# A change to a kernel

A Trainium2 kernel in Tile for eight cores. Each change is traced through the code before it is run; then its result is given, and at the end why.

## The reference

~~~python
import math
import jax, jax.numpy as jnp
from jax import lax
import numpy as np
D_MODEL = 1024
BATCH = 1
SEQ = 2048
DEPTH = 1
HEAD_DIM = 64
A_Q_HEADS = 8
A_KV_HEADS = 2
A_GROUP = A_Q_HEADS // A_KV_HEADS
B_HEADS = 4
B_V_DIM = 2 * HEAD_DIM
A_Q = A_Q_HEADS * HEAD_DIM
A_KV = A_KV_HEADS * HEAD_DIM
B_QK = B_HEADS * 2 * HEAD_DIM
B_V = B_HEADS * B_V_DIM
MIX_WIDTH = A_Q + B_V
IN_WIDTH = A_Q + 2 * A_KV + 2 * B_QK + B_V
D_FF = 4 * D_MODEL
GRID_W = 64
ROPE_THETA = 10000.0
REL_BUCKETS = 32
REL_MAX_DIST = 128
Q_BLOCK = 128
EPS = 1e-6
kernel_name = "hymba_style_gqa_diffattn_encoder_layer"
def rmsnorm(x, g):
    xf = x.astype(jnp.float32)
    y = xf * lax.rsqrt(jnp.mean(xf * xf, axis=-1, keepdims=True) + EPS)
    return (y * g.astype(jnp.float32)).astype(x.dtype)
def axial_rope_tables(seq_len, dtype):
    rows = seq_len // GRID_W
    row = jnp.broadcast_to(jnp.arange(rows)[:, None], (rows, GRID_W)).reshape(-1).astype(jnp.float32)
    col = jnp.broadcast_to(jnp.arange(GRID_W)[None, :], (rows, GRID_W)).reshape(-1).astype(jnp.float32)
    half = HEAD_DIM // 2
    inv_freq = 1.0 / (ROPE_THETA ** (jnp.arange(0, half, 2, dtype=jnp.float32) / half))
    ang_r = row[:, None] * inv_freq[None, :]
    ang_c = col[:, None] * inv_freq[None, :]
    return tuple(t.astype(dtype) for t in (jnp.cos(ang_r), jnp.sin(ang_r), jnp.cos(ang_c), jnp.sin(ang_c)))
def rope_rotate(x, cos, sin):
    x1, x2 = jnp.split(x, 2, axis=-1)
    c = cos[None, :, None, :]
    s = sin[None, :, None, :]
    return jnp.concatenate([x1 * c - x2 * s, x2 * c + x1 * s], axis=-1)
def apply_axial_rope(x, tables):
    cr, sr, cc, sc = tables
    xr, xc = jnp.split(x, 2, axis=-1)
    return jnp.concatenate([rope_rotate(xr, cr, sr), rope_rotate(xc, cc, sc)], axis=-1)
def t5_bucket(rel):
    nb = REL_BUCKETS // 2
    max_exact = nb // 2
    ret = (rel > 0).astype(jnp.int32) * nb
    n = jnp.abs(rel)
    nf = jnp.maximum(n, 1).astype(jnp.float32)
    large = max_exact + (jnp.log(nf / max_exact) / math.log(REL_MAX_DIST / max_exact) * (nb - max_exact)).astype(jnp.int32)
    large = jnp.minimum(large, nb - 1)
    return ret + jnp.where(n < max_exact, n, large)
def gqa_axial_attention(q, k, v):
    B, S = q.shape[0], q.shape[1]
    nblk = S // Q_BLOCK
    scale = HEAD_DIM ** -0.5
    qb = q.reshape(B, nblk, Q_BLOCK, A_KV_HEADS, A_GROUP, HEAD_DIM).transpose(1, 0, 3, 4, 2, 5)
    kt = k.transpose(0, 2, 1, 3)
    vt = v.transpose(0, 2, 1, 3)
    def block(qblk):
        s = jnp.einsum('bkgqd,bksd->bkgqs', qblk, kt).astype(jnp.float32) * scale
        p = jax.nn.softmax(s, axis=-1)
        return jnp.einsum('bkgqs,bksd->bkgqd', p.astype(vt.dtype), vt)
    o = lax.map(block, qb)
    return o.transpose(1, 0, 4, 2, 3, 5).reshape(B, S, A_Q)
def differential_attention(q, k, v, lam, rel_bias):
    B, S = q.shape[0], q.shape[1]
    nblk = S // Q_BLOCK
    scale = HEAD_DIM ** -0.5
    qb = q.reshape(B, nblk, Q_BLOCK, B_HEADS, 2, HEAD_DIM).transpose(1, 0, 3, 4, 2, 5)
    kt = k.transpose(0, 2, 3, 1, 4)
    vt = v.transpose(0, 2, 1, 3)
    starts = jnp.arange(nblk, dtype=jnp.int32) * Q_BLOCK
    k_pos = jnp.arange(S, dtype=jnp.int32)
    lam32 = lam.astype(jnp.float32)
    def block(args):
        qblk, start = args
        q_pos = start + jnp.arange(Q_BLOCK, dtype=jnp.int32)
        bucket = t5_bucket(k_pos[None, :] - q_pos[:, None])
        bias = rel_bias[bucket].astype(jnp.float32).transpose(2, 0, 1)
        s = jnp.einsum('bhcqd,bhcsd->bhcqs', qblk, kt).astype(jnp.float32) * scale + bias[None, :, None]
        p = jax.nn.softmax(s, axis=-1)
        attn = p[:, :, 0] - lam32 * p[:, :, 1]
        return jnp.einsum('bhqs,bhse->bhqe', attn.astype(vt.dtype), vt)
    o = lax.map(block, (qb, starts))
    return o.transpose(1, 0, 3, 2, 4).reshape(B, S, B_HEADS, B_V_DIM)
def setup_float32(seed: int = 0) -> dict:
    key = jax.random.key(0)
    ks = jax.random.split(key, 20)
    f32 = jnp.float32
    nrm = lambda k, shape, s: jax.random.normal(k, shape, f32) * s
    return {
        "x": nrm(ks[0], (BATCH, SEQ, D_MODEL), 1.0),
        "attn_norm_g": 1.0 + nrm(ks[1], (DEPTH, D_MODEL), 0.05),
        "w_in": nrm(ks[2], (DEPTH, D_MODEL, IN_WIDTH), D_MODEL ** -0.5),
        "a_q_norm_g": 1.0 + nrm(ks[3], (DEPTH, HEAD_DIM), 0.05),
        "a_k_norm_g": 1.0 + nrm(ks[4], (DEPTH, HEAD_DIM), 0.05),
        "b_q_norm_g": 1.0 + nrm(ks[5], (DEPTH, HEAD_DIM), 0.05),
        "b_k_norm_g": 1.0 + nrm(ks[6], (DEPTH, HEAD_DIM), 0.05),
        "lambda_q1": nrm(ks[7], (DEPTH, HEAD_DIM), 0.1),
        "lambda_k1": nrm(ks[8], (DEPTH, HEAD_DIM), 0.1),
        "lambda_q2": nrm(ks[9], (DEPTH, HEAD_DIM), 0.1),
        "lambda_k2": nrm(ks[10], (DEPTH, HEAD_DIM), 0.1),
        "b_subln_g": 1.0 + nrm(ks[11], (DEPTH, B_V_DIM), 0.05),
        "rel_bias": nrm(ks[12], (REL_BUCKETS, B_HEADS), 0.5),
        "w_out": nrm(ks[13], (DEPTH, MIX_WIDTH, D_MODEL), MIX_WIDTH ** -0.5),
        "mlp_norm_g": 1.0 + nrm(ks[14], (DEPTH, D_MODEL), 0.05),
        "w_up": nrm(ks[15], (DEPTH, D_MODEL, D_FF), D_MODEL ** -0.5),
        "w_down": nrm(ks[16], (DEPTH, D_FF, D_MODEL), D_FF ** -0.5),
    }
def reference_float32(x, attn_norm_g, w_in, a_q_norm_g, a_k_norm_g, b_q_norm_g, b_k_norm_g,
              lambda_q1, lambda_k1, lambda_q2, lambda_k2, b_subln_g, rel_bias,
              w_out, mlp_norm_g, w_up, w_down):
    B, S, _ = x.shape
    rope_tables = axial_rope_tables(S, x.dtype)
    split_pts = np.cumsum([A_Q, A_KV, A_KV, B_QK, B_QK])[:].tolist()
    for l in range(DEPTH):
        h = rmsnorm(x, attn_norm_g[l])
        proj = jnp.einsum('bsd,de->bse', h, w_in[l])
        qa, ka, va, qb, kb, vb = jnp.split(proj, split_pts, axis=-1)
        qa = rmsnorm(qa.reshape(B, S, A_Q_HEADS, HEAD_DIM), a_q_norm_g[l])
        ka = rmsnorm(ka.reshape(B, S, A_KV_HEADS, HEAD_DIM), a_k_norm_g[l])
        qa = apply_axial_rope(qa, rope_tables).reshape(B, S, A_KV_HEADS, A_GROUP, HEAD_DIM)
        ka = apply_axial_rope(ka, rope_tables)
        va = va.reshape(B, S, A_KV_HEADS, HEAD_DIM)
        out_a = gqa_axial_attention(qa, ka, va)
        lambda_init = 0.8 - 0.6 * math.exp(-0.3 * l)
        lam = (jnp.exp(jnp.sum(lambda_q1[l].astype(jnp.float32) * lambda_k1[l].astype(jnp.float32)))
               - jnp.exp(jnp.sum(lambda_q2[l].astype(jnp.float32) * lambda_k2[l].astype(jnp.float32)))
               + lambda_init)
        qb = rmsnorm(qb.reshape(B, S, B_HEADS, 2, HEAD_DIM), b_q_norm_g[l])
        kb = rmsnorm(kb.reshape(B, S, B_HEADS, 2, HEAD_DIM), b_k_norm_g[l])
        vb = vb.reshape(B, S, B_HEADS, B_V_DIM)
        ob = differential_attention(qb, kb, vb, lam, rel_bias)
        out_b = (rmsnorm(ob, b_subln_g[l]) * (1.0 - lambda_init)).reshape(B, S, B_V)
        mixed = jnp.concatenate([out_a, out_b], axis=-1)
        x = x + jnp.einsum('bse,ed->bsd', mixed, w_out[l])
        h = rmsnorm(x, mlp_norm_g[l])
        u = jnp.einsum('bsd,df->bsf', h, w_up[l])
        u = jnp.square(jax.nn.relu(u))
        x = x + jnp.einsum('bsf,fd->bsd', u, w_down[l])
    return x
_drawn_inputs = setup_float32
def setup_float32(seed=0):
    import zlib
    import numpy as np
    out = dict(_drawn_inputs(seed))
    spreads = {}
    factors = {'a_q_norm_g': 8.0,
     'a_k_norm_g': 8.0,
     'lambda_k1': 23.44,
     'lambda_q2': 31.866,
     'lambda_k2': 53.156,
     'lambda_q1': 8.0}
    for name, (base, spread) in spreads.items():
        noise = np.random.default_rng([zlib.crc32(name.encode()), seed]).standard_normal(out[name].shape)
        drawn = base * np.exp(spread * noise) if base else spread * noise
        out[name] = __import__('jax').numpy.asarray(drawn.astype(out[name].dtype))
    for name, factor in factors.items():
        out[name] = (out[name] * factor).astype(out[name].dtype)
    return out
def setup_inputs():
    return {k: jnp.asarray(v).astype(jnp.bfloat16) for k, v in setup_float32(0).items()}
def reference(**inputs):
    out = reference_float32(**{k: v.astype(jnp.float32) for k, v in inputs.items()})
    return jax.tree.map(lambda v: v.astype(jnp.bfloat16), out)
~~~

## The kernel

This version passes the check below. Parts that the changes do not touch are left out, as marked.

~~~python
import math
from contextlib import ExitStack
import numpy as np
import ml_dtypes
import concourse.bass as bass
from concourse import mybir
F32 = mybir.dt.float32
BF = mybir.dt.bfloat16
FH = mybir.dt.float16
ACT = mybir.ActivationFunctionType
ALU = mybir.AluOpType
AX = mybir.AxisListType
EPS = 1e-6
LAMBDA_INIT = 0.8 - 0.6 * math.exp(0.0)
GROUPS = [list(range(8))]
LAG = 5
FIRST = 1
def input_shard_spec():
    return {"x": (None, ("core_a", "core_b", "hbm"), None)}
def _rope_tables():
    half = 32
    inv = (1.0 / (np.float32(10000.0) ** (np.arange(0, half, 2, dtype=np.float32) / np.float32(half)))).astype(np.float32)
    pos = np.arange(2048)
    ar = (pos // 64).astype(np.float32)[:, None] * inv[None, :]
    ac = (pos % 64).astype(np.float32)[:, None] * inv[None, :]
    cr, sr, cc, sc = np.cos(ar), np.sin(ar), np.cos(ac), np.sin(ac)
    c = np.concatenate([cr, cr, cc, cc], axis=1)
    s = np.concatenate([-sr, sr, -sc, sc], axis=1)
    return np.concatenate([c, s], axis=1).astype(np.float32)
def _bucket(rel):
    n = np.abs(rel)
    edges = np.array([12, 16, 23, 32, 46, 64, 91])
    large = 8 + (n[..., None] >= edges).sum(-1)
    return (rel > 0) * 16 + np.where(n < 8, n, np.minimum(large, 15))
# ... lines 35 to 50 left out
def _far_tables():
    t = np.zeros((8, 32, 2304), np.float32)
    for r in range(8):
        t[r, _bucket(np.arange(2304) - 256 * r - 255), np.arange(2304)] = 1.0
    return t.reshape(256, 2304).astype(ml_dtypes.bfloat16)
def _consts():
    c = np.zeros((128, 256), np.float32)
    c[:, 0:128] = np.eye(128)
    c[:, 128:256] = np.eye(128)[::-1]
    return c.astype(ml_dtypes.bfloat16)
def kernel(tc, ins, outs):
    nc = tc.nc
    out = outs[0]
    E_ = mybir.EngineType
    PE = E_.PE
# ... lines 66 to 71 left out
    onef_d = nc.inline_tensor(_far_tables(), name="bias_onehot_all")
    wf_d = nc.dram_tensor("bias_line_all", [4, 2304], BF)
    krow = np.zeros((2, 2, 2048), np.float16)
    krow[0, 0], krow[1, 1] = 64.0, 64.0
    krow_d = nc.inline_tensor(krow.reshape(2, 4096), name="k_rows")
    w_d = nc.dram_tensor("bias_line", [4, 1024], BF)
    es = ExitStack()
    P0 = es.enter_context(tc.sbuf_pool(name="P0", bufs=1))
    Ws = ExitStack()
    W = Ws.enter_context(tc.sbuf_pool(name="W", bufs=1, side="right"))
    KVs = ExitStack()
    KV = KVs.enter_context(tc.sbuf_pool(name="KV", bufs=1))
    INs = ExitStack()
    TM = INs.enter_context(tc.sbuf_pool(name="TM", bufs=1, side="right"))
    IN = INs.enter_context(tc.sbuf_pool(name="IN", bufs=1, side="right"))
    PS = es.enter_context(tc.psum_pool(name="PS", bufs=3))
    def b2(name, dt=F32):
        return PS.tile([128, 2, 512] if dt == F32 else [128, 2, 1024], dt, name=name, tag="b2")
    def po(name, dt=F32):
        return PS.tile([128, 2, 512] if dt == F32 else [128, 2, 1024], dt, name=name, tag="o", bufs=1)
    warm = P0.tile([128, 1], F32, name="warm")
    nc.vector.memset(warm[:], 1.0)
    wz = P0.tile([128, 512], BF, name="wz")
    nc.vector.memset(wz[:], 0.0)
    wps = b2("ps_warm")
    def warm_pe(n):
        for _ in range(n):
            nc.tensor.matmul(wps[:, 0, 0:96], lhsT=wz[:, 0:128], rhs=wz[:, 0:96], start=True, stop=True)
    qaug = KV.tile([128, 8, 256], FH, name="qaug")
    kaug = KV.tile([128, 2, 8, 256], FH, name="kaug")
    nc.vector.memset(kaug[64:128], 0.0)
    nc.vector.memset(qaug[64:128], 0.0)
    x_sb = P0.tile([128, 2, 1024], BF, name="x_sb")
    xv = ins["x"][0].rearrange("(t p) d -> p t d", p=128)
    w_in = ins["w_in"][0].rearrange("(c p) n -> p c n", p=128)
    cons = P0.tile([128, 256], BF, name="cons")
    w_kb, w_vb, w_qb = {}, {}, {}
    w_qb[1] = IN.tile([128, 8, 256], BF, name="w_qb1")
    gT = IN.tile([16, 128], BF, name="gT")
    w_kva = IN.tile([128, 8, 256], BF, name="w_kva")
    w_qa = IN.tile([128, 8, 512], BF, name="w_qa")
    for w, k, i in ((w_kb, "kb", 0), (w_vb, "vb", 0), (w_qb, "qb", 0), (w_kb, "kb", 1), (w_vb, "vb", 1)):
        w[i] = IN.tile([128, 8, 256], BF, name="w_%s%d" % (k, i))
    def load_half(w, i, c0):
        nc.sync.dma_start(out=w[i][:], in_=w_in[:, :, c0 + i * 256:c0 + (i + 1) * 256])
    rope = IN.tile([128, 2, 128], F32, name="rope")
    oneh = IN.tile([32, 1032], BF, name="oneh")
    gb = KV.tile([128, 2, 64], BF, name="gb")
    g2 = KV.tile([128, 2], BF, name="g2")
    lamv = KV.tile([128, 4, 64], BF, name="lamv")
    subg = KV.tile([128, 128], BF, name="subg")
    rb = KV.tile([32, 4], BF, name="rb")
    rbs = KV.tile([32, 4], BF, name="rbs")
    pro = ExitStack()
    two = ExitStack()
    two.enter_context(tc.manual_schedule(engines={E_.Pool, E_.PE}))
    pro.enter_context(tc.manual_schedule(engines={E_.SP, E_.Activation, E_.DVE}))
    warm_pe(74)
    nc.sync.dma_start(out=x_sb[:, 0, :], in_=xv[:, 0, :])
    nc.scalar.dma_start(out=x_sb[:, 1, :], in_=xv[:, 1, :])
    nc.gpsimd.dma_start(out=cons[:], in_=cons_d[:, :])
    nc.scalar.preload_act_table_set("natural_log_exp_and_others")
    nc.sync.dma_start(out=gT[0:8, :], in_=ins["attn_norm_g"][0].rearrange("(c p) -> c p", p=128))
    nc.sync.dma_start(out=gT[8:16, :], in_=ins["mlp_norm_g"][0].rearrange("(c p) -> c p", p=128))
    nc.sync.dma_start(out=w_kva[:], in_=w_in[:, :, 512:768])
    nc.gpsimd.dma_start(out=gb[:, 1, :], in_=ins["a_k_norm_g"][0].partition_broadcast(128))
    nc.gpsimd.dma_start(out=gb[:, 0, :], in_=ins["a_q_norm_g"][0].partition_broadcast(128))
    nc.gpsimd.dma_start(out=rb[:], in_=ins["rel_bias"][:, :])
    frow = IN.tile([128, 256], BF, name="frow")
    nc.gpsimd.dma_start(out=frow[:, 0:64], in_=ins["b_q_norm_g"][0].partition_broadcast(128))
    nc.gpsimd.dma_start(out=frow[:, 64:128], in_=ins["b_k_norm_g"][0].partition_broadcast(128))
    nc.gpsimd.dma_start(out=frow[:, 128:256], in_=ins["rel_bias"].rearrange("b h -> (b h)").partition_broadcast(128))
    pid_s = nc.sync.partition_id()
    nc.sync.dma_start(
        out=rope[:], in_=rope_d[bass.ds(pid_s * 256, 256), :].rearrange("(t p) c -> p t c", p=128)
    )
    nc.sync.dma_start(out=w_qa[:], in_=w_in[:, :, 0:512])
    nc.sync.dma_start(out=oneh[:], in_=oneh_d[bass.ds(pid_s * 32, 32), :])
    load_half(w_kb, 0, 1280)
    load_half(w_vb, 0, 1792)
    load_half(w_qb, 0, 768)
    nc.sync.dma_start(out=kaug[64:66].rearrange("p k s t -> p (k s t)"), in_=krow_d[:, :])
    for i, k in enumerate(["b_q_norm_g", "b_k_norm_g"]):
        for c in range(2):
            nc.sync.dma_start(out=g2[c * 64:(c + 1) * 64, i:i + 1], in_=ins[k][0].rearrange("(p o) -> p o", o=1))
    ident, anti = cons[:, 0:128], cons[:, 128:256]
    identh = P0.tile([128, 128], FH, name="identh")
    nc.vector.tensor_copy(out=identh[:], in_=ident)
    onesc = P0.tile([128, 1], BF, name="onesc")
    nc.vector.memset(onesc[:], 1.0)
    recvA = KV.tile([128, 8, 516], FH, name="recvA")
    recvBt = KV.tile([128, 2, 8, 1028], BF, name="recvBt")
    recvB = [recvBt[:, i] for i in range(2)]
    sendA = IN.tile([128, 516], FH, name="sendA")
    sendB = [(IN, KV)[i].tile([128, 1028], BF, name="sendB%d" % i) for i in range(2)]
    vA_s = sendA[:, 256:516].bitcast(BF).rearrange("p (t k e) -> p t k e", t=2, k=2)
    vB_s = [t[:, 512:1028].rearrange("p (t h e) -> p t h e", t=2, h=2) for t in sendB]
    nc.vector.memset(vA_s[:, :, :, 64:65], 1.0)
    for t in vB_s:
        nc.vector.memset(t[:, :, :, 128:129], 1.0)
    qpair = KV.tile([128, 4, 256], FH, name="qpair")
    qbT = KV.tile([128, 4, 256], BF, name="qbT")
    mpad = KV.tile([128, 2, 66], BF, name="mpad")
    mhalf = KV.tile([128, 16], F32, name="mhalf")
    nc.gpsimd.memset(mhalf[:], -0.5)
    nc.gpsimd.memset(mpad[:], 0.0)
    epsc = P0.tile([128, 1], F32, name="epsc")
    nc.vector.memset(epsc[:], EPS)
    def rsqrt_act(ms, n, pool, tag):
        a = pool.tile([128, n], F32, name="rsa", tag=tag)
        nc.scalar.activation(out=a[:], in_=ms, func=ACT.Ln, bias=epsc[:])
        nc.scalar.activation(out=a[:], in_=a[:], func=ACT.Exp, scale=-0.5)
        return a
    gcol = P0.tile([128, 16], F32, name="gcol")
    xT = IN.tile([128, 8, 256], FH, name="xT")
    ssx = TM.tile([128, 2], F32, name="x_ss")
    rx = []
    for tb in range(2):
        junk = TM.tile([128, 1024], BF, name="x_sq%d" % tb, tag="x_sq")
        nc.scalar.activation(
            out=junk[:], in_=x_sb[:, tb, :], func=ACT.Square, scale=1.0 / 32, accum_out=ssx[:, tb:tb + 1]
        )
        rx.append(rsqrt_act(ssx[:, tb:tb + 1], 1, TM, "x%d" % tb))
    dgs = []
    for tb in range(2):
        dg = TM.tile([128, 128], FH, name="dg%d" % tb)
        nc.vector.tensor_scalar(out=dg[:], in0=ident, scalar1=rx[tb][:], scalar2=None, op0=ALU.mult)
        dgs.append(dg)
    for tb in range(2):
        ps = b2("ps_x%d" % tb)
        for c in range(8):
            nc.tensor.matmul(
                ps[:, c // 4, (c % 4) * 128:(c % 4 + 1) * 128], lhsT=x_sb[:, tb, c * 128:(c + 1) * 128], rhs=dgs[tb][:],
                start=True, stop=True,
            )
        if tb == 0:
            pg = po("pg", BF)
            nc.tensor.transpose(pg[:, 0, 0:16], gT[:], ident[0:16, 0:16])
            nc.vector.tensor_copy(out=gcol[:], in_=pg[:, 0, 0:16])
        warm_pe(8 + 12 * tb)
        nc.vector.tensor_tensor(
            out=xT[:, 0:4, tb * 128:(tb + 1) * 128],
            in0=ps[:, 0, :].rearrange("p (c t) -> p c t", c=4),
            in1=gcol[:, 0:4].unsqueeze(2).to_broadcast([128, 4, 128]),
            op=ALU.mult,
        )
        for c in range(4, 8):
            nc.scalar.activation(
                out=xT[:, c, tb * 128:(tb + 1) * 128], in_=ps[:, 1, (c - 4) * 128:(c - 3) * 128], func=ACT.Copy,
                scale=gcol[:, c:c + 1],
            )
    ropeq = IN.tile([128, 2, 2, 64], FH, name="ropeq")
    ropek = IN.tile([128, 2, 2, 64], FH, name="ropek")
    def fold_rope(tab, gi, scl):
        g = gb[:, gi, :]
        gs = IN.tile([128, 2, 64], F32, name="gs%d" % gi)
        nc.vector.tensor_scalar(out=gs[:, 0, :], in0=g, scalar1=scl, scalar2=None, op0=ALU.mult)
        gv = g.rearrange("p (a b c) -> p a b c", a=2, b=2)
        gw = gs[:, 1, :].rearrange("p (a b c) -> p a b c", a=2, b=2)
        nc.vector.tensor_scalar(out=gw[:, :, 0, :], in0=gv[:, :, 1, :], scalar1=scl, scalar2=None, op0=ALU.mult)
        nc.vector.tensor_scalar(out=gw[:, :, 1, :], in0=gv[:, :, 0, :], scalar1=scl, scalar2=None, op0=ALU.mult)
        nc.vector.tensor_tensor(
            out=tab[:], in0=rope[:].rearrange("p t (a d) -> p t a d", a=2),
            in1=gs[:].unsqueeze(1).to_broadcast([128, 2, 2, 64]), op=ALU.mult
        )
    fold_rope(ropek, 1, 1.0)
    fb = IN.tile([128, 192], F32, name="fb")
    nc.vector.scalar_tensor_tensor(
        out=fb[:, 0:64], in0=frow[:, 0:64], scalar=8.0, in1=frow[:, 64:128], op0=ALU.mult, op1=ALU.mult
    )
    nc.vector.tensor_scalar(out=fb[:, 64:192], in0=frow[:, 128:256], scalar1=2.0, scalar2=None, op0=ALU.mult)
    nc.vector.scalar_tensor_tensor(out=fb[:], in0=fb[:], scalar=-1.0, in1=fb[:], op0=ALU.mult, op1=ALU.max)
    fm = IN.tile([128, 2], F32, name="fm")
    nc.vector.tensor_reduce(out=fm[:, 0:1], in_=fb[:, 0:64], axis=AX.X, op=ALU.max)
    nc.vector.tensor_reduce(out=fm[:, 1:2], in_=fb[:, 64:192], axis=AX.X, op=ALU.max)
    fi = P0.tile([1, 2], I32, name="fi")
    ff = KV.tile([128, 1], F32, name="ff")
    nc.vector.tensor_scalar(
        out=ff[:], in0=fm[:, 0:1], scalar1=fm[:, 1:2], scalar2=60.0, op0=ALU.add, op1=ALU.is_lt
# ... lines 251 to 253 left out
    def proj(w, n, name, ps=None, part=range(16)):
        if ps is None:
            ps = b2(name)
        for tb in range(2):
            for c in range(8):
                if tb * 8 + c not in part:
                    continue
                nc.tensor.matmul(
                    ps[:, tb, 0:n], lhsT=xT[:, c, tb * 128:(tb + 1) * 128], rhs=w[:, c, 0:n], start=(c == 0), stop=(c == 7)
                )
        return ps
    def hn_sq(src, n, name):
        sq = TM.tile([128, 2, n, 64], F32, name=name + "_sq", tag="sq%d" % n)
        nc.scalar.activation(out=sq[:], in_=src, func=ACT.Square, scale=0.125)
        return sq
    def hn_r(sq, n, name, eng=nc.vector):
        ms = TM.tile([128, 2 * n], F32, name=name + "_ms", tag="ms%d" % n)
        eng.tensor_reduce(
            out=ms[:], in_=sq[:].rearrange("p t h d -> p (t h) d"), axis=AX.X, op=ALU.add
        )
        return rsqrt_act(ms[:], 2 * n, TM, "hn%d" % n)
    def hn_xn(src, r, n, name, dt):
        xn = TM.tile([128, 2, n, 64], dt, name=name + "_xn", tag="xn%d%s" % (n, dt))
        rv = r[:].rearrange("p (t h) -> p t h", t=2)
        nc.vector.tensor_tensor(
            out=xn[:], in0=src, in1=rv.unsqueeze(3).to_broadcast([128, 2, n, 64]), op=ALU.mult
        )
        return xn
    def do_rope(xn, tab, n, name):
        t1 = TM.tile([128, 2, n, 64], FH, name=name + "_t1", tag="t1%d" % n)
        t2 = TM.tile([128, 2, n, 64], FH, name=name + "_t2", tag="t2%d" % n)
        if n == 8:
            ob = TM.tile([128, 4, 2, 2, 64], FH, name=name + "_ro", tag="ro%d" % n)
        else:
            ob = TM.tile([128, 2, n, 64], FH, name=name + "_ro", tag="ro%d" % n)
        for tb in range(2):
            nc.vector.tensor_tensor(
                out=t1[:, tb], in0=xn[:, tb], in1=tab[:, tb, 0, :].unsqueeze(1).to_broadcast([128, n, 64]), op=ALU.mult
            )
            xw = xn[:, tb].rearrange("p n (a b c) -> p n a b c", a=2, b=2)
            tv = t2[:, tb].rearrange("p n (a b c) -> p n a b c", a=2, b=2)
            sv = tab[:, tb, 1, :].rearrange("p (a b c) -> p a b c", a=2, b=2)
            for b in range(2):
                nc.vector.tensor_tensor(
                    out=tv[:, :, :, b, :],
                    in0=xw[:, :, :, 1 - b, :],
                    in1=sv[:, :, b, :].unsqueeze(1).to_broadcast([128, n, 2, 16]),
                    op=ALU.mult,
                )
# ... lines 303 to 312 left out
    PA = KVs.enter_context(tc.sbuf_pool(name="PA", bufs=2))
    mps = {}
    def a_max(g):
        j, u = g // 8, g % 8
        tb, ch = u // 4, u % 4
        if ch == 0:
            mps[j, tb] = PA.tile([128, 2, 4], F32, name="mp", tag="mp")
        mp = mps[j, tb]
        ps = b2("ps_mx")
        for kk in range(2):
            nc.tensor.matmul(
                ps[:, kk, :],
                lhsT=qpair[kk * 64:(kk + 1) * 64, j, tb * 128:(tb + 1) * 128],
                rhs=recvA[kk * 64:(kk + 1) * 64, ch * 2:ch * 2 + 2, 0:256],
                start=True,
                stop=True,
            )
        nc.vector.tensor_reduce(out=mp[:, :, ch], in_=ps[:], axis=AX.X, op=ALU.max)
        if ch == 3:
            nc.vector.tensor_reduce(out=mpad[:, tb, 64:66], in_=mp[:], axis=AX.X, op=ALU.max)
    def a_aug(j, tb):
        ps = b2("ps_mt")
        nc.tensor.matmul(ps[0:66, 0, 0:128], lhsT=mpad[:, tb, :], rhs=ident, start=True, stop=True)
        nc.vector.tensor_scalar(
            out=qaug[64:66, :, tb * 128:(tb + 1) * 128].rearrange("p (k j) q -> p k j q", k=2)[:, :, j, :],
            in0=ps[64:66, 0, 0:128].unsqueeze(1).to_broadcast([2, 2, 128]),
            scalar1=-1.0 / 64, scalar2=None, op0=ALU.mult,
        )
    def hv(ps, n):
        return ps[:, :, 0:n * 64].rearrange("p t (h d) -> p t h d", h=n)
    def transpose8(tp, bank, src, idt):
        for tb in range(2):
            xf = src[:, tb].rearrange("p n d -> p (n d)")
            for h in range(4):
                nc.tensor.transpose(
                    tp[:, bank, h * 256 + tb * 128:h * 256 + (tb + 1) * 128], xf[:, h * 128:(h + 1) * 128], idt
                )
    def bias_lines():
        wl = IN.tile([4, 1024], BF, name="wl")
        ps = b2("p_w")
        for i in range(2):
            nc.tensor.matmul(ps[0:4, i, :], lhsT=rbs[:], rhs=oneh[:, i * 512:(i + 1) * 512], start=True, stop=True)
        nc.scalar.activation(out=wl[:], in_=ps[0:4].rearrange("p a b -> p (a b)"), func=ACT.Exp)
        nc.sync.dma_start(out=w_d[:, :], in_=wl[:])
        rbb = IN.tile([32, 4, 128], BF, name="rbb")
        nc.gpsimd.tensor_copy(out=rbb[:], in_=rbs[:].unsqueeze(2).to_broadcast([32, 4, 128]))
        return rbb
    cfar = KV.tile([128, 4, 8], F32, name="cfar")
    ebias = KV.tile([128, 4, 768], BF, name="ebias")
    def near_bias():
        w = w_d[:, :]
        for i, y in enumerate((129, 1, 257, 129, 513, 769)):
            nc.sync.dma_start(
                out=ebias[:, :, i * 128:(i + 1) * 128], in_=bass.AP(w.tensor, w.offset + y, [[1, 128], [1024, 4], [1, 128]])
            )
    def half_copy(ps, name, into=None):
        pc, sq = into or (
            TM.tile([128, 2, 4, 64], F32, name=name + "_pc", tag="hpc", bufs=3)[:],
            TM.tile([128, 2, 4, 64], F32, name=name + "_sq", tag="hsq", bufs=2)[:],
        )
        nc.scalar.copy(out=pc, in_=hv(ps, 4))
        nc.scalar.activation(out=sq, in_=pc, func=ACT.Square, scale=0.125)
        return pc, sq
    def half_ms_pool(sq):
        sq = sq.rearrange("p t h d -> p (t h) d")
        n = 32
        while n:
            nc.gpsimd.tensor_tensor(out=sq[:, :, 0:n], in0=sq[:, :, 0:n], in1=sq[:, :, n:2 * n], op=ALU.add)
            n //= 2
        return sq[:, :, 0]
    def half_ms(sq, name):
        ms = TM.tile([128, 8], F32, name=name + "_ms")
        nc.vector.tensor_reduce(out=ms[:], in_=sq.rearrange("p t h d -> p (t h) d"), axis=AX.X, op=ALU.add)
        return ms[:]
    def half_apply(pc, ms, name, pool=TM):
        r = rsqrt_act(ms, 8, pool, name)
        xn = pool.tile([128, 2, 4, 64], BF, name=name + "_xn")
        for tb in range(2):
            nc.gpsimd.tensor_tensor(
                out=xn[:, tb], in0=pc[:, tb], in1=r[:, tb * 4:tb * 4 + 4].unsqueeze(2).to_broadcast([128, 4, 64]), op=ALU.mult
            )
        return xn
    def kb_send(i, xk):
        tp = b2("tp_kb", BF) if i else po("tp_kb", BF)
        for tb in range(2):
            for h in range(2):
                nc.tensor.transpose(
                    tp[:, 0, h * 256 + tb * 128:h * 256 + (tb + 1) * 128],
                    xk[:, tb, h * 2:h * 2 + 2].rearrange("p n d -> p (n d)"), ident,
                )
        nc.scalar.copy(out=sendB[i][:, 0:512], in_=tp[:, 0, 0:512])
        cc.remote_dma_broadcast_einops(recvB[i], sendB[i][:], remote_sem=semB[i], repeat="R p f -> S p R f")
        cc.wait_inc(semB[i], 16, acquire=[recvB[i]])
    def vb_copy(i, ps):
        nc.scalar.copy(out=vB_s[i][:, :, :, 0:128], in_=ps[:, :, 0:256].rearrange("p t (h e) -> p t h e", h=2))
    def qb_transpose(i, xq):
        tp = b2("tp_qb")
        for tb in range(2):
            for h in range(2):
                nc.tensor.matmul(
                    tp[:, 0, h * 256 + tb * 128:h * 256 + (tb + 1) * 128],
                    lhsT=xq[:, tb, h * 2:h * 2 + 2].rearrange("p n d -> p (n d)"), rhs=anti, start=True, stop=True,
                )
        nc.scalar.activation(
            out=qbT[:, i * 2:i * 2 + 2, :].rearrange("p h t -> p (h t)"), in_=tp[:, 0, :], func=ACT.Copy, scale=gqz[:]
        )
    def far_bias():
        ps = po("p_cf")
        for h in range(4):
            nc.tensor.matmul(ps[:, 0, h * 8:h * 8 + 8], lhsT=rbb[:, h, :], rhs=oneh[:, 1024:1032], start=True, stop=True)
        nc.scalar.activation(out=cfar[:].rearrange("p h r -> p (h r)"), in_=ps[:, 0, 0:32], func=ACT.Exp)
    ccs = ExitStack()
    cc = ccs.enter_context(tc.collective(replica_groups=GROUPS, shared_outs=[recvA[:], recvBt[:]], sems=3))
# ... lines 426 to 430 left out
    fold_rope(ropeq, 0, 0.125)
    pqa = [b2("p_qa0"), po("p_qa1")]
    hq = [p[:, 0, :].rearrange("p (h d) -> p h d", h=8) for p in pqa]
    def proj_qa(tb, cs):
        for c in cs:
            nc.tensor.matmul(
                pqa[tb][:, 0, :], lhsT=xT[:, c, tb * 128:(tb + 1) * 128], rhs=w_qa[:, c, :], start=(c == 0), stop=(c == 7)
            )
    proj_qa(0, range(8))
    xn = hn_xn(hv(pka, 2), r, 2, "ka", FH)
    kr = do_rope(xn, ropek, 2, "ka")
    qsq = [TM.tile([128, 8, 64], F32, name="qa_sq%d" % tb, tag="qsq%d" % tb) for tb in range(2)]
    qms = [TM.tile([128, 8], F32, name="qa_ms%d" % tb) for tb in range(2)]
    qxn = [TM.tile([128, 8, 64], FH, name="qa_xn%d" % tb) for tb in range(2)]
    qro = [TM.tile([128, 4, 2, 64], FH, name="qa_ro%d" % tb) for tb in range(2)]
    def qa_sq(tb):
        nc.scalar.activation(out=qsq[tb][:], in_=hq[tb], func=ACT.Square, scale=0.125)
    def qa_ms(tb):
        nc.vector.tensor_reduce(out=qms[tb][:], in_=qsq[tb][:], axis=AX.X, op=ALU.add)
    def qa_xn(tb, r):
        nc.vector.tensor_tensor(out=qxn[tb][:], in0=hq[tb], in1=r[:].unsqueeze(2).to_broadcast([128, 8, 64]), op=ALU.mult)
    def qa_rope(tb):
        t1, t2 = qa_products(tb)
        qa_add(tb, t1, t2)
    def qa_products(tb):
        t1 = TM.tile([128, 8, 64], FH, name="qa_t1", tag="qa_t1")
        t2 = TM.tile([128, 8, 64], FH, name="qa_t2", tag="qa_t2")
        nc.vector.tensor_tensor(
            out=t1[:], in0=qxn[tb][:], in1=ropeq[:, tb, 0, :].unsqueeze(1).to_broadcast([128, 8, 64]), op=ALU.mult
        )
        xw = qxn[tb][:].rearrange("p n (a b c) -> p n a b c", a=2, b=2)
        tv = t2[:].rearrange("p n (a b c) -> p n a b c", a=2, b=2)
        sv = ropeq[:, tb, 1, :].rearrange("p (a b c) -> p a b c", a=2, b=2)
        for b in range(2):
            nc.vector.tensor_tensor(
                out=tv[:, :, :, b, :], in0=xw[:, :, :, 1 - b, :],
                in1=sv[:, :, b, :].unsqueeze(1).to_broadcast([128, 8, 2, 16]), op=ALU.mult,
            )
        return t1, t2
    def qa_add(tb, t1, t2):
        nc.vector.tensor_tensor(
            out=qro[tb][:].rearrange("p j k d -> p k j d"), in0=t1[:].rearrange("p (k j) d -> p k j d", k=2),
            in1=t2[:].rearrange("p (k j) d -> p k j d", k=2), op=ALU.add
        )
    def qa_transpose(tb):
        tp = po("tp_qp", FH)
        for j in range(4):
            nc.tensor.transpose(
                tp[:, 0, j * 128:(j + 1) * 128], qro[tb][:, j].rearrange("p k d -> p (k d)"), identh[:]
            )
        nc.scalar.copy(
            out=qpair[:, :, tb * 128:(tb + 1) * 128], in_=tp[:, 0, 0:512].rearrange("p (j q) -> p j q", j=4)
        )
    qa_sq(0)
    proj_qa(1, range(5))
    qa_ms(0)
    rq0 = rsqrt_act(qms[0][:], 8, TM, "qa0")
    tp = b2("tp_ka", FH)
    for tb in range(2):
        nc.tensor.transpose(tp[:, 0, tb * 128:(tb + 1) * 128], kr[:, tb].rearrange("p n d -> p (n d)"), identh[:])
    proj_qa(1, range(5, 8))
    nc.vector.tensor_copy(out=sendA[:, 0:256], in_=tp[:, 0, 0:256])
# ... lines 493 to 502 left out
    rbb = bias_lines()
    rq1 = rsqrt_act(qms[1][:], 8, TM, "qa1")
    nc.sync.dma_start(out=kaug[0:64, 0], in_=recvA[0:64, :, 0:256])
    nc.sync.dma_start(out=kaug[0:64, 1], in_=recvA[64:128, :, 0:256])
    pkb = proj(w_kb[0], 256, "p_kb")
    qa_xn(1, rq1)
# ... lines 509 to 516 left out
    qa_transpose(1)
    nc.sync.dma_start(out=qaug[0:64, 0:4, :], in_=qpair[0:64, :, :])
    nc.sync.dma_start(out=qaug[0:64, 4:8, :], in_=qpair[64:128, :, :])
    load_half(w_qb, 1, 768)
    a_max(0)
# ... lines 522 to 528 left out
    gqk = KV.tile([128, 1], F32, name="gqk")
    nc.gpsimd.tensor_tensor(out=gqk[:], in0=g2[:, 0:1], in1=g2[:, 1:2], op=ALU.mult)
    gqz = KV.tile([128, 1], F32, name="gqz")
    nc.gpsimd.tensor_scalar(out=gqk[:], in0=gqk[:], scalar1=0.125, scalar2=None, op0=ALU.mult)
    nc.gpsimd.tensor_scalar(out=gqz[:], in0=gqk[:], scalar1=-1.0 / 64, scalar2=None, op0=ALU.add)
    nc.gpsimd.tensor_tensor(out=gqz[:], in0=gqz[:], in1=ff[:], op=ALU.mult)
    nc.gpsimd.tensor_scalar(out=gqz[:], in0=gqz[:], scalar1=1.0 / 64, scalar2=None, op0=ALU.add)
    a_max(3)
    pcq, sqq = half_copy(pqb, "qb0")
# ... lines 538 to 542 left out
    for i, k in enumerate(["lambda_q1", "lambda_q2", "lambda_k1", "lambda_k2"]):
        nc.sync.dma_start(out=lamv[:, i, :], in_=ins[k][0].partition_broadcast(128))
    nc.sync.dma_start(out=subg[:], in_=ins["b_subln_g"][0].partition_broadcast(128))
    near_bias()
    pro.close()
    neglam = KV.tile([128, 1], F32, name="neglam")
    subz = KV.tile([128, 128], BF, name="subz")
    gate_t = P0.tile([1, 1], BF, name="gate")
    w_out_sb = W.tile([128, 8, 1024], BF, name="w_out_sb")
    def late_consts():
        lp = KV.tile([128, 2, 64], F32, name="lp")
        ls = KV.tile([128, 2], F32, name="ls")
        le = KV.tile([128, 2], F32, name="le")
        nc.vector.tensor_tensor(out=lp[:], in0=lamv[:, 0:2, :], in1=lamv[:, 2:4, :], op=ALU.mult)
        nc.vector.tensor_reduce(out=ls[:], in_=lp[:], axis=AX.X, op=ALU.add)
        nc.scalar.activation(out=le[:], in_=ls[:], func=ACT.Exp)
        nc.gpsimd.tensor_tensor(out=neglam[:], in0=le[:, 1:2], in1=le[:, 0:1], op=ALU.subtract)
        nc.gpsimd.tensor_scalar(out=neglam[:], in0=neglam[:], scalar1=-LAMBDA_INIT, scalar2=None, op0=ALU.add)
        nc.gpsimd.tensor_scalar(out=subz[:], in0=subg[:], scalar1=ff[:], scalar2=None, op0=ALU.mult)
    kept = {}
    def lead_work(v):
        if v == 0:
            kept["xq0"] = half_apply(pcq, msq, "qb0")
            kept["v"] = proj(w_vb[1], 256, "p_vb", po("p_vb"), range(0, 8))
        elif v == 1:
            proj(w_vb[1], 256, "p_vb", kept["v"], range(8, 16))
            vb_copy(1, kept["v"])
            kept["mk"] = half_ms_pool(ck[1])
        elif v == 2:
            qb_transpose(0, kept["xq0"])
            kept["q"] = proj(w_qb[1], 256, "p_qb", po("p_qb"), range(0, 4))
        elif v == 3:
            proj(w_qb[1], 256, "p_qb", kept["q"], range(4, 16))
# ... lines 576 to 595 left out
    def load_up(pool, i, gate=True):
        t = pool.tile([128, 8, 1024], BF, name="w_up_sb%d" % i)
        if gate:
            nc.gpsimd.tensor_copy(out=t[0:1, 0, 0:1], in_=gate_t[:])
        nc.sync.dma_start(out=t[:], in_=w_up[:, :, i * 1024:(i + 1) * 1024])
        w_up_sb[i] = t
    Us = ExitStack()
    ATs = ExitStack()
    pools = {}
    def open_pools():
        INs.close()
        U = Us.enter_context(tc.sbuf_pool(name="U", bufs=1, side="right", reuse_waits="tile"))
        pools["U"] = U
        pools["PB"] = ATs.enter_context(tc.sbuf_pool(name="PB", bufs=2, side="right", reuse_waits="tile"))
    def load_rest():
        nc.gpsimd.tensor_copy(out=gate_t[:], in_=sendB[1][0:1, 0:1])
        nc.gpsimd.tensor_copy(out=w_out_sb[0:1, 0, 0:1], in_=gate_t[:])
        nc.sync.dma_start(out=w_out_sb[:], in_=ins["w_out"][0].rearrange("(c p) n -> p c n", p=128))
        load_up(pools["U"], 0)
        load_up(pools["U"], 1)
    mixed = P0.tile([128, 2, 1024], BF, name="mixed")
    slow = P0.tile([128, 2, 512], BF, name="slow")
    nc.gpsimd.memset(slow[:], 0.0)
    mixA = mixed[:, :, 0:512].rearrange("p t (k j e) -> p t k j e", k=2, j=4)
    slots = {}
    for e in (nc.vector, nc.gpsimd):
        p_ = e.partition_id()
        slots[e] = (e, e.snap(p_), e.snap((p_ + 7) % 8), e.snap((p_ + 1) % 8))
    ptB = {}
    def b_scores(h, s):
        if s == 0:
            ptB[h] = pools["PB"].tile([128, 8, 2, 2, 256], BF, name="ptB", tag="ptB")
        pt = ptB[h]
        st = b2("stB")
        for kt in range(2):
            for c in range(2):
                nc.tensor.matmul(
                    st[:, c, kt * 256:(kt + 1) * 256],
                    lhsT=recvB[h // 2][c * 64:(c + 1) * 64, s, (h % 2) * 256 + kt * 128:(h % 2) * 256 + kt * 128 + 128],
                    rhs=qbT[c * 64:(c + 1) * 64, h, :],
                    start=True,
                    stop=True,
                )
        nc.scalar.activation(
            out=pt[:, s, :, :, :].rearrange("p c k q -> p (c k q)"),
            in_=st[:].rearrange("p c q -> p (c q)"),
            func=ACT.Exp,
        )
    def b_vscale(h):
        for t in range(2):
            vo = 512 + t * 258 + (h % 2) * 129
            v = recvB[h // 2][:, :, vo:vo + 129]
            nc.gpsimd.tensor_tensor(
                out=v, in0=v, in1=cfar[:, h, :].unsqueeze(2).to_broadcast([128, 8, 129]), op=ALU.mult
            )
    def b_fix(h):
        pt = ptB[h]
        def fix(eng, sl, kt0, kt1, q0, q1, e0, e1):
            a = pt[:, bass.ds(sl, 1), :, kt0:kt1, q0:q1].rearrange("p s c k q -> p (s c) (k q)")
            e = ebias[:, h, e0:e1].unsqueeze(1).to_broadcast([128, 2, e1 - e0])
            eng.tensor_tensor(out=a, in0=a, in1=e, op=ALU.mult)
        (dv, sm, _, _), (gp, _, sl_, sr) = slots[nc.vector], slots[nc.gpsimd]
        fix(dv, sm, 0, 2, 0, 256, 0, 512)
        fix(gp, sl_, 1, 2, 0, 128, 512, 640)
        fix(gp, sr, 0, 1, 128, 256, 640, 768)
    started = set()
    uid = [0]
    def acc(o, bank, ap, lhsT, rhs, last):
        key = (uid[0], bank)
        nc.tensor.matmul(
            ap, lhsT=lhsT, rhs=rhs, start=key not in started, stop=last, skip_group_check=True
        )
        started.add(key)
    def b_pv(h, s, o):
        pt = ptB[h]
        for kt in range(2):
            vofs = 512 + kt * 258 + (h % 2) * 129
            for i in range(4):
                bank, ofs = (0, i * 129) if i < 3 else (1, 0)
                acc(
                    o, bank, o[:, bank, ofs:ofs + 129], pt[:, s, i // 2, kt, (i % 2) * 128:(i % 2 + 1) * 128],
                    recvB[h // 2][:, s, vofs:vofs + 129], s == 7 and kt == 1,
                )
    osBs = {}
    def b_evac(h, o):
        os_ = PA.tile([128, 4, 129], F32, name="osB", tag="osB", bufs=2)
        nc.vector.tensor_copy(out=os_[:, 0:3, :], in_=o[:, 0, 0:387].rearrange("p (i e) -> p i e", i=3))
        nc.vector.tensor_copy(out=os_[:, 3, :], in_=o[:, 1, 0:129])
        osBs[h] = os_
    def b_post(h, dst=None, gain=None):
# ... lines 686 to 688 left out
        r = PA.tile([128, 4], F32, name="rB", tag="rB")
# ... lines 690 to 693 left out
        ob = PA.tile([128, 2, 128], F32, name="obB", tag="obB", bufs=1)
        for qb in range(2):
            t = PA.tile([128, 128], F32, name="tB", tag="tB")
# ... lines 697 to 702 left out
        yc = PA.tile([128, 2, 128], F32, name="ycB", tag="ycB", bufs=1)
        nc.vector.tensor_scalar(out=yc[:], in0=ob[:], scalar1=-(2.0 ** 72), scalar2=2.0 ** 72, op0=ALU.max, op1=ALU.min)
        yield
        sq = PA.tile([128, 2, 128], F32, name="sqB", tag="sqB", bufs=1)
        nc.vector.scalar_tensor_tensor(out=sq[:], in0=yc[:], scalar=2.0 ** -64, in1=yc[:], op0=ALU.mult, op1=ALU.mult)
        yield
        ss = PA.tile([128, 2], F32, name="ssB", tag="ssB")
        nc.vector.tensor_reduce(out=ss[:], in_=sq[:], axis=AX.X, op=ALU.add)
        yield
        fin = PA.tile([128, 2], F32, name="finB", tag="finB")
# ... lines 713 to 716 left out
        ms = PA.tile([128, 2], F32, name="msB", tag="msB")
# ... lines 718 to 721 left out
        rr = PA.tile([128, 2], F32, name="rrB", tag="rrB")
        nc.gpsimd.tensor_tensor(out=rr[:], in0=ms[:], in1=mhalf[:, 0:2], op=ALU.pow)
        yield
        nc.vector.tensor_tensor(out=rr[:], in0=rr[:], in1=fin[:], op=ALU.mult)
# ... lines 726 to 733 left out
    def a_scores(j, u):
        tb, kv, half = u // 4, (u // 2) % 2, u % 2
        h = kv * 4 + j
        st = b2("stA")
        for i in range(8):
            nc.tensor.matmul(
                st[:, i // 4, (i % 4) * 128:(i % 4 + 1) * 128],
                lhsT=kaug[:, kv, half * 4 + i // 2, (i % 2) * 128:(i % 2 + 1) * 128],
                rhs=qaug[:, h, tb * 128:(tb + 1) * 128],
                start=True,
                stop=True,
            )
        pt = PA.tile([128, 8, 128], BF, name="ptA", tag="ptA", bufs=LAG + 3)
        nc.scalar.activation(
            out=pt[:].rearrange("p k q -> p (k q)"), in_=st[:].rearrange("p k q -> p (k q)"), func=ACT.Exp
        )
        ptA[j, u] = pt
    def a_pv(j, u, o):
        tb, kv, half = u // 4, (u // 2) % 2, u % 2
        pt = ptA[j, u]
        ofs = 129 + (kv * 2 + tb) * 65
        for i in range(8):
            vofs = 256 + (i % 2) * 130 + kv * 65
            acc(
                o, 1, o[:, 1, ofs:ofs + 65], pt[:, i, :],
                recvA[:, half * 4 + i // 2, vofs:vofs + 65].bitcast(BF), half == 1 and i == 7,
            )
    def a_evac(j, o):
        ov = o[:, 1, 129:389].rearrange("p (k t e) -> p t k e", k=2, t=2)
        r = PA.tile([128, 2, 2], F32, name="rA", tag="rA")
        nc.vector.reciprocal(out=r[:], in_=ov[:, :, :, 64])
        nc.vector.tensor_tensor(
            out=mixA[:, :, :, j, :], in0=ov[:, :, :, 0:64], in1=r[:].unsqueeze(3).to_broadcast([128, 2, 2, 64]), op=ALU.mult
        )
    mixT = P0.tile([128, 8, 256], BF, name="mixT")
    xps = {}
    def xacc(d, cs):
        if d // 4 not in xps:
            xps[d // 4] = b2("x1T%d" % (d // 4))
        t = xps[d // 4]
        uid[0] = 100 + d // 4
        ap = t[:, (d % 4) // 2, (d % 2) * 256:(d % 2 + 1) * 256]
        for c in cs:
            if c < 0:
                for tb in range(2):
                    acc(t, (d % 4) // 2, ap[:, tb * 128:(tb + 1) * 128], x_sb[:, tb, d * 128:(d + 1) * 128], ident, False)
            else:
                acc(t, (d % 4) // 2, ap, w_out_sb[:, c, d * 128:(d + 1) * 128], mixT[:, c, :], c == 7)
    def mix_t(c0, n):
        tp = b2("tp_mix")
        flat = tp[:].rearrange("p a b -> p (a b)")
        for c in range(c0, c0 + n):
            for tb in range(2):
                nc.tensor.matmul(
                    flat[:, (c - c0) * 256 + tb * 128:(c - c0) * 256 + (tb + 1) * 128],
                    lhsT=mixed[:, tb, c * 128:(c + 1) * 128], rhs=ident if c < 4 else anti, start=True, stop=True,
                )
        nc.scalar.copy(out=mixT[:, c0:c0 + n, :].rearrange("p c t -> p (c t)"), in_=flat[:, 0:n * 256])
# ... lines 792 to 840 left out
    with tc.If(safe == 0, preferred_fallthrough_block=False), tc.sbuf_pool(name="SL", bufs=1, side="right") as SL:
        s1 = pools["PB"].tile([128, 8192], BF, name="s1", tag="ptB")
        onef, wlf = s1[0:32, 0:2304], s1[0:4, 2304:4608]
        nc.sync.dma_start(out=onef, in_=onef_d[bass.ds(pid_s * 32, 32), :])
        ps = b2("ps_sl")
# ... lines 846 to 851 left out
        cm = SL.tile([128, 2], F32, name="cm")
# ... lines 853 to 858 left out
        hf4 = SL.tile([128, 4, 2176], BF, name="hf4")
# ... lines 860 to 868 left out
        yf = SL.tile([128, 2, 128], BF, name="yf")
        qz = SL.tile([128, 128], BF, name="qz")
        mx = SL.tile([128, 3], F32, name="mx")
# ... lines 872 to 939 left out
    ML = es.enter_context(tc.sbuf_pool(name="ML", bufs=1, reuse_waits="tile"))
    MT = es.enter_context(tc.sbuf_pool(name="MT", bufs=2, reuse_waits="tile"))
    hT = ML.tile([128, 8, 256], BF, name="hT")
    sqT = ML.tile([128, 8, 256], BF, name="sqT")
    x1b = ML.tile([128, 8, 256], BF, name="x1b")
    x1 = ML.tile([128, 2, 1024], F32, name="x1")
# ... lines 946 to 960 left out
    for i in range(4):
        t = ML.tile([128, 8, 1024], BF, name="w_dn%d" % i)
# ... lines 963 to 966 left out
    uT = ML.tile([128, 32, 256], BF, name="uT")
    def up(f4):
        ps = b2("ps_u")
# ... lines 970 to 982 left out
        ur = MT.tile([128, 1024], BF, name="ur", tag="ur")
# ... lines 984 to 987 left out
    r2 = P0.tile([128, 2], F32, name="r2")
# ... lines 989 to 991 left out
        ps = po("ps_ss")
        for tb in range(2):
# ... lines 994 to 1000 left out
        for tb in range(2):
# ... lines 1002 to 1008 left out
    ysb = ML.tile([128, 2, 1024], BF, name="ysb")
    Us.close()
    YP = es.enter_context(tc.sbuf_pool(name="YP", bufs=1, side="right", reuse_waits="tile"))
    pieces = [(0, 0, 512), (0, 512, 512), (1, 0, 256), (1, 256, 256), (1, 512, 256), (1, 768, 128), (1, 896, 128)]
    yall = [YP.tile([128, 8, n], BF, name="yall%d" % i) for i, (_, _, n) in enumerate(pieces)]
    with tc.collective(replica_groups=GROUPS, shared_outs=[y[:] for y in yall], sems=len(pieces)) as cc:
        for i, (tb, d0, n) in enumerate(pieces):
# ... lines 1016 to 1035 left out
~~~

## The check

Each version is built for the chip and then run in the instruction-level simulator with its race detector on. The run must end, and the outputs must be finite and agree with the reference within bounds. A version can fail by a data race, a semaphore race, a deadlock, NaN or inf, wrong values, a read of memory that it has not written, or a refusal by the build. The simulator fills memory that was never written with NaN and refuses most reads of bytes that still belong to an earlier tile. Tile gives a tile its slot at its first write; tiles of one tag take their slots in the order in which the code first writes them, while other ready work may be reordered; a deadlock over slots is found when the kernel is built.

## Change 1, to the kernel above

~~~diff
--- before.py
+++ after.py
@@ -99,7 +99,6 @@
             nc.tensor.matmul(wps[:, 0, 0:96], lhsT=wz[:, 0:128], rhs=wz[:, 0:96], start=True, stop=True)
     qaug = KV.tile([128, 8, 256], FH, name="qaug")
     kaug = KV.tile([128, 2, 8, 256], FH, name="kaug")
-    nc.vector.memset(kaug[64:128], 0.0)
     nc.vector.memset(qaug[64:128], 0.0)
     x_sb = P0.tile([128, 2, 1024], BF, name="x_sb")
     xv = ins["x"][0].rearrange("(t p) d -> p t d", p=128)
@@ -126,7 +125,7 @@
     two = ExitStack()
     two.enter_context(tc.manual_schedule(engines={E_.Pool, E_.PE}))
     pro.enter_context(tc.manual_schedule(engines={E_.SP, E_.Activation, E_.DVE}))
-    warm_pe(74)
+    warm_pe(60)
     nc.sync.dma_start(out=x_sb[:, 0, :], in_=xv[:, 0, :])
     nc.scalar.dma_start(out=x_sb[:, 1, :], in_=xv[:, 1, :])
     nc.gpsimd.dma_start(out=cons[:], in_=cons_d[:, :])
@@ -175,6 +174,7 @@
     mhalf = KV.tile([128, 16], F32, name="mhalf")
     nc.gpsimd.memset(mhalf[:], -0.5)
     nc.gpsimd.memset(mpad[:], 0.0)
+    nc.gpsimd.memset(kaug[64:128], 0.0)
     epsc = P0.tile([128, 1], F32, name="epsc")
     nc.vector.memset(epsc[:], EPS)
     def rsqrt_act(ms, n, pool, tag):
@@ -185,39 +185,36 @@
     gcol = P0.tile([128, 16], F32, name="gcol")
     xT = IN.tile([128, 8, 256], FH, name="xT")
     ssx = TM.tile([128, 2], F32, name="x_ss")
-    rx = []
-    for tb in range(2):
-        junk = TM.tile([128, 1024], BF, name="x_sq%d" % tb, tag="x_sq")
-        nc.scalar.activation(
-            out=junk[:], in_=x_sb[:, tb, :], func=ACT.Square, scale=1.0 / 32, accum_out=ssx[:, tb:tb + 1]
-        )
-        rx.append(rsqrt_act(ssx[:, tb:tb + 1], 1, TM, "x%d" % tb))
-    dgs = []
-    for tb in range(2):
-        dg = TM.tile([128, 128], FH, name="dg%d" % tb)
-        nc.vector.tensor_scalar(out=dg[:], in0=ident, scalar1=rx[tb][:], scalar2=None, op0=ALU.mult)
-        dgs.append(dg)
+    dgs = [TM.tile([128, 128], FH, name="dg%d" % tb) for tb in range(2)]
+    junk = [TM.tile([128, 1024], BF, name="x_sq%d" % tb) for tb in range(2)]
+    nc.scalar.activation(out=junk[0][:], in_=x_sb[:, 0, :], func=ACT.Square, scale=1.0 / 32, accum_out=ssx[:, 0:1])
+    nc.vector.scalar_tensor_tensor(
+        out=junk[1][:], in0=x_sb[:, 1, :], scalar=1.0 / 1024, in1=x_sb[:, 1, :], op0=ALU.mult, op1=ALU.mult,
+        accum_out=ssx[:, 1:2],
+    )
+    rx = [rsqrt_act(ssx[:, tb:tb + 1], 1, TM, "x%d" % tb) for tb in range(2)]
+    pg = po("pg", BF)
+    nc.tensor.transpose(pg[:, 0, 0:16], gT[:], ident[0:16, 0:16])
+    nc.vector.tensor_scalar(out=dgs[0][:], in0=ident, scalar1=rx[0][:], scalar2=None, op0=ALU.mult)
+    nc.vector.tensor_copy(out=gcol[:], in_=pg[:, 0, 0:16])
+    nc.vector.tensor_scalar(out=dgs[1][:], in0=ident, scalar1=rx[1][:], scalar2=None, op0=ALU.mult)
     for tb in range(2):
         ps = b2("ps_x%d" % tb)
+        flat = ps[:].rearrange("p a b -> p (a b)")
         for c in range(8):
             nc.tensor.matmul(
-                ps[:, c // 4, (c % 4) * 128:(c % 4 + 1) * 128], lhsT=x_sb[:, tb, c * 128:(c + 1) * 128], rhs=dgs[tb][:],
-                start=True, stop=True,
-            )
-        if tb == 0:
-            pg = po("pg", BF)
-            nc.tensor.transpose(pg[:, 0, 0:16], gT[:], ident[0:16, 0:16])
-            nc.vector.tensor_copy(out=gcol[:], in_=pg[:, 0, 0:16])
-        warm_pe(8 + 12 * tb)
+                flat[:, c * 128:(c + 1) * 128], lhsT=x_sb[:, tb, c * 128:(c + 1) * 128], rhs=dgs[tb][:], start=True, stop=True
+            )
+        warm_pe((2, 10)[tb])
         nc.vector.tensor_tensor(
-            out=xT[:, 0:4, tb * 128:(tb + 1) * 128],
-            in0=ps[:, 0, :].rearrange("p (c t) -> p c t", c=4),
-            in1=gcol[:, 0:4].unsqueeze(2).to_broadcast([128, 4, 128]),
+            out=xT[:, 0:5, tb * 128:(tb + 1) * 128],
+            in0=flat[:, 0:640].rearrange("p (c t) -> p c t", c=5),
+            in1=gcol[:, 0:5].unsqueeze(2).to_broadcast([128, 5, 128]),
             op=ALU.mult,
         )
-        for c in range(4, 8):
+        for c in range(5, 8):
             nc.scalar.activation(
-                out=xT[:, c, tb * 128:(tb + 1) * 128], in_=ps[:, 1, (c - 4) * 128:(c - 3) * 128], func=ACT.Copy,
+                out=xT[:, c, tb * 128:(tb + 1) * 128], in_=flat[:, c * 128:(c + 1) * 128], func=ACT.Copy,
                 scale=gcol[:, c:c + 1],
             )
     ropeq = IN.tile([128, 2, 2, 64], FH, name="ropeq")
~~~

### Trace

1. The diff, hunk by hunk.
 - `nc.vector.memset(kaug[64:128], 0.0)` leaves the top of the kernel.
 - `warm_pe(74)` becomes `warm_pe(60)`: writes to `wps[:, 0, 0:96]`, tag "b2".
 - `nc.gpsimd.memset(kaug[64:128], 0.0)` arrives after the `mpad` memset.
 - The sum of squares for block 1 moves to the Vector engine with `accum_out=ssx[:, 1:2]`; `junk` becomes two tiles with their own default tags; `rsqrt_act` is called after both.
 - `pg` (tag "o", bufs=1) and its transpose move ahead of the `ps_x` matmuls; `gcol` is copied between the two `dg` writes.
 - `ps_x` is addressed through `flat`; the warm counts become 2 and 10; the evacuation splits 5/3 instead of 4/4.

2. kaug. Does the zeroing now land after the rows of 64.0? The printed writer is `nc.sync.dma_start(out=kaug[64:66].rearrange("p k s t -> p (k s t)"), in_=krow_d[:, :])`. It stands in the SP loads, ahead of `qpair`, `mpad` and `mhalf` in the code. The new memset stands after `nc.gpsimd.memset(mpad[:], 0.0)`, so it comes after the DMA in program order. Both write partitions 64 and 65, all 4096 fp16 elements of each. Tile tracks write-after-write through the access history, so the memset waits for the DMA and then overwrites it. Before the change the memset was traced first and the DMA waited on it.

3. What do partitions 64 and 65 hold afterwards? `krow[0, 0], krow[1, 1] = 64.0, 64.0`: partition 64 has 64.0 for k=0, partition 65 has 64.0 for k=1. After the memset both are 0.0. The later printed writes to `kaug` are `kaug[0:64, 0]` and `kaug[0:64, 1]` from `recvA`, which touch partitions 0 to 63 only. No printed line puts 64.0 back. The omitted ranges 251-253, 426-430, 493-502, 509-516 and 522-528 could hold such a line only if the passing code loaded the rows twice, which nothing printed suggests.

4. What is the effect? `a_aug` writes `qaug[64:66]` as `-1.0 / 64` times the row maximum found by `a_max`. In `a_scores` the matmul contracts all 128 partitions of `kaug[:, kv, ...]` and `qaug[:, h, ...]`. With 64.0 in row 64+kv, the score becomes s - max. With 0.0 there, the score is the raw s, and `ACT.Exp` is applied to it without any other shift: the activation has no bias.

5. How large is raw s? `a_q_norm_g` and `a_k_norm_g` are drawn near 1.0 and multiplied by 8.0. After rmsnorm each head vector has norm 8, and the gains raise it to about 64. `fold_rope(ropeq, 0, 0.125)` puts the scale on q. So s = 0.125 · 64 · 64 · cos = 512 · cos. Over 64 dimensions cos has a deviation near 1/8, so s has a deviation near 64. The row maximum over 2048 keys is about 3.4 deviations, near 200. fp32 exp overflows above 88.7, and the bf16 `ptA` has the same exponent range.

6. Does anything clamp it? `pt` is written straight from `st` by Exp. Values with s above 88.7 become +Inf, and the skill page on ScalarE states that exp gives +Inf for +Inf and describes clamping of out-of-range inputs; for exp an input past the high threshold takes the high saturation result. Whether that is Inf or a large finite value, P·V and the ones column in V then hold Inf or near the fp32 limit. With Inf in the column and in the numerators, `nc.vector.reciprocal` gives 0 and the product with Inf is NaN; Inf of both signs in one PV sum also gives NaN. Since rows with a maximum above 88 are nearly all of them, this reaches `mixA`, `mixT` and the residual.

7. Could the order be different, with the DMA last? The Pool and SP engines are both under `manual_schedule`, so their own order is the code's order, and the dependency between them follows the trace order: DMA first. It is tracked, so no race arises, only the wrong final contents. Does this form a cycle? Pool waits for one SP DMA that itself needs nothing from Pool in the printed lines; it closes.

8. `ssx`. Is 1/1024 equal to the old scale? Square with scale 1/32 gives x²/1024; `(x · 1/1024) · x` gives the same, and the accumulator output sums along the free dimension. `ssx[:, 0:1]` is written by ScalarE and `ssx[:, 1:2]` by VectorE, disjoint columns. Both inputs of the Vector instruction are the same `x_sb` slice at partition 0, so the quadrants agree. `rsqrt_act` uses tags "x0" and "x1", as before.

9. `pg`. The transpose now precedes the `ps_x` matmuls. It reads `gT` (16 rows, both DMAs printed earlier) and `ident`. Its slot is tag "o" with one buffer, and its only printed reader is the `gcol` copy; `po("p_qa1")` comes much later. `gcol` is written before the evacuation reads it.

10. `flat`. `ps` is [128, 2, 512] fp32, 4 KiB, two banks. Column c·128 for c=0..3 lies in bank 0 and c=4..7 in bank 1, so each 128-column matmul output stays in one bank. The evacuation of 640 columns by VectorE reads bank 0 and the first quarter of bank 1 (c=4), while ScalarE reads c=5..7 of bank 1. That is two engines reading one bank. The page on PSUM says reads against reads collide in hardware too, but Tile's bank tracker serialises same-bank pairs of two engines within a tensor, so ScalarE waits for VectorE. It costs time, not values. `gcol[:, 0:5]` broadcasts to [128, 5, 128], matching the output shape.

11. Space. `junk` gains one tile of 2 KiB per partition in TM, on the right side. The total cannot be formed from the printed lines, and the growth is small.

12. Weighing. The certain fault is the order at `kaug[64:66]`: the memset traced after `krow_d`'s DMA erases the 64.0 rows, so the maximum is never subtracted in the attention of the A heads. With raw scores near 200, the exponentials overflow. The first sign expected is Inf in `ptA`, followed by NaN after the reciprocal; a finite but wrong result would need the exp table to saturate below the fp32 limit. The remaining places hold.

Verdict before the run: it produces NaN or inf (chance of passing: 4 in 100).

### Result

The version produced NaN or inf.

~~~text
concourse.bass_interp.WorkerFailure: Worker process crashed during simulation: 1 (exit code 1), 2 (exit code 1), 3 (exit code 1), 4 (exit code 1), 5 (exit code 1), 6 (exit code 1), 7 (exit code 1), 8 (exit code 1)
Worker 1 raised bass_rust.NonfiniteError: dt.float32@stA_621_set:[[1024, 128], [1, 1024]]_acted has 10904 nonfinite elements, 8.319091796875%
(The other workers' errors are in this exception's `raised`, and on stderr.)
~~~

## Trying a fix

Steps 2 to 6 found it. Exp's result on `stA_621` has 10904 of 128 x 1024 elements nonfinite, 8.319 %, because the rows of 64.0 in `kaug[64:66]` were zeroed. A repair must zero `kaug[64:128]` before the `krow_d` DMA, still on Pool; `qaug` keeps the right order.

~~~diff
--- before.py
+++ after.py
@@ -141,4 +141,5 @@
     nc.gpsimd.dma_start(out=frow[:, 64:128], in_=ins["b_k_norm_g"][0].partition_broadcast(128))
     nc.gpsimd.dma_start(out=frow[:, 128:256], in_=ins["rel_bias"].rearrange("b h -> (b h)").partition_broadcast(128))
+    nc.gpsimd.memset(kaug[64:128], 0.0)
     pid_s = nc.sync.partition_id()
     nc.sync.dma_start(
@@ -175,5 +176,4 @@
     nc.gpsimd.memset(mhalf[:], -0.5)
     nc.gpsimd.memset(mpad[:], 0.0)
-    nc.gpsimd.memset(kaug[64:128], 0.0)
     epsc = P0.tile([128, 1], F32, name="epsc")
     nc.vector.memset(epsc[:], EPS)
~~~

The memset now precedes the `krow_d` DMA in program order, so SP waits for Pool and 64.0 is the last value written to rows 64 and 65. Pool reaches the memset after issuing loads that need nothing from that DMA, so no cycle forms. No tile is added. The rest of the change already ran as far as the scores without a report; a fault in the later stages, hidden by the crash, remains possible but unlikely. Chance of passing: 93 in 100.

The patched version passed the check.

The pass confirms that the order of the memset and the `krow_d` DMA was the fault; the patched version was not run on a chip. The patch cures it: the zeroing stays on Pool and the rows of 64.0 are written last. It gives up the late place of the memset, so the DMA and the SP loads behind it wait for Pool. The "must" above is too strict: leaving the memset where change 1 put it and issuing the `krow_d` DMA after it should also do, since the 64.0 would again be written last.

## Why change 1 failed

Tile keeps overlapping writes in the order in which the code traces them, so the last traced write decides what `kaug[64:66]` holds. Before the change the zeroing stood at the top of the kernel, ahead of the DMA, and that place alone protected the constants. A chip would be harmed too, though that is not run: the lost rows follow from the program's own order. Whether its exp table returns Inf or a large finite value there, the attention output is ruined.

The trace in hindsight. The forecast was right. Steps 2 and 3 decided it, and steps 4 and 5 gave the size: a deviation of 64 puts the overflow limit at about 1.39 deviations, a one-sided tail of roughly 8.2 % if the scores are taken as Gaussian, close to the share in the message.

Step 3 leaned on left-out ranges holding no second load of the rows. The failure bears that out, and the patched version, which changes only the place of the memset, passes. Step 6 left open Inf or a large finite value; the message shows nonfinite elements in the simulator, in the Exp output itself, ahead of the reciprocal. On the chip that point stays open. Steps 8 to 10 named no second fault, and the patched version keeps those edits.

To carry over. When a zeroing memset moves to another place in the program, list every write to the same partitions that now stands before it: Tile keeps the traced order of overlapping writes, so a constant loaded earlier is erased without any race.
